# A change to a kernel

A Trainium2 kernel in Tile. Each change is traced through the code before it is run; then its result is given, and at the end why.

## The inputs

From the reference program:

~~~python
D_MODEL = 1024
BATCH = 1
SEQ = 1024
DEPTH = 2
DEC_BATCH = 8
DEC_SEQ = 1
PAST_LEN = 8192
PAGE_SIZE = 128
N_MIXERS = 2
EXPAND = 2
D_INNER = EXPAND * D_MODEL
A_EXPAND_RATIO = 128
A_HEADS = D_MODEL // A_EXPAND_RATIO
A_DK = A_EXPAND_RATIO
A_DV = D_INNER // A_HEADS
A_CHUNK = 64
B_CHUNK = 128
B_GROUPS = 8
B_DG = D_INNER // B_GROUPS
PLE_DIM = 256
N_A = (DEPTH + 1) // 2
N_B = DEPTH // 2
EPS = 1e-6
kernel_name = "hgrn2_chunkmlp_hybrid_step"
_drawn_inputs = setup_inputs
def setup_inputs(seed: int = 0) -> dict:
    key = jax.random.key(seed)
    ks = jax.random.split(key, 24)
    nrm = jax.random.normal
    f32 = jnp.float32
    return {
        "x_prompt": nrm(ks[0], (BATCH, SEQ, D_MODEL), f32),
        "x_sample": nrm(ks[1], (DEC_BATCH, DEC_SEQ, D_MODEL), f32),
        "state_hgrn": nrm(ks[2], (N_A, DEC_BATCH, A_HEADS, A_DK, A_DV), f32),
        "p_prompt": nrm(ks[3], (DEPTH, BATCH, SEQ, PLE_DIM), f32),
        "p_sample": nrm(ks[4], (DEPTH, DEC_BATCH, DEC_SEQ, PLE_DIM), f32),
        "norm_mix": 1.0 + 0.05 * nrm(ks[5], (DEPTH, D_MODEL), f32),
        "w_in_a": nrm(ks[6], (N_A, D_MODEL, 3 * D_INNER), f32) * D_MODEL ** -0.5,
        "lb_logits": nrm(ks[7], (N_A, A_HEADS * A_DK), f32),
        "gnorm_a": 1.0 + 0.05 * nrm(ks[8], (N_A, A_DV), f32),
        "w_out_a": nrm(ks[9], (N_A, D_INNER, D_MODEL), f32) * D_INNER ** -0.5,
        "w_in_b": nrm(ks[10], (N_B, D_MODEL, 3 * D_INNER), f32) * D_MODEL ** -0.5,
        "ln_v_g": 1.0 + 0.05 * nrm(ks[11], (N_B, D_INNER), f32),
        "ln_v_b": 0.02 * nrm(ks[12], (N_B, D_INNER), f32),
        "w_spatial": nrm(ks[13], (N_B, B_GROUPS, B_CHUNK, B_CHUNK), f32) * B_CHUNK ** -0.5,
        "b_spatial": 1.0 + 0.1 * nrm(ks[14], (N_B, B_GROUPS, B_CHUNK), f32),
        "w_out_b": nrm(ks[15], (N_B, D_INNER, D_MODEL), f32) * D_INNER ** -0.5,
        "norm_ple": 1.0 + 0.05 * nrm(ks[16], (DEPTH, D_MODEL), f32),
        "w_ple_gate": nrm(ks[17], (DEPTH, D_MODEL, D_MODEL), f32) * D_MODEL ** -0.5,
        "w_ple_proj": nrm(ks[18], (DEPTH, PLE_DIM, D_MODEL), f32) * PLE_DIM ** -0.5,
        "norm_final": 1.0 + 0.05 * nrm(ks[19], (D_MODEL,), f32),
    }
def setup_inputs(seed=0):
    import zlib
    import numpy as np
    out = dict(_drawn_inputs(seed))
    spreads = {}
    factors = {'ln_v_b': 2.907, 'norm_ple': 5.219}
    for name, (base, spread) in spreads.items():
        noise = np.random.default_rng([zlib.crc32(name.encode()), seed]).standard_normal(out[name].shape)
        drawn = base * np.exp(spread * noise) if base else spread * noise
        out[name] = __import__('jax').numpy.asarray(drawn.astype(out[name].dtype))
    for name, factor in factors.items():
        out[name] = (out[name] * factor).astype(out[name].dtype)
    return out
~~~

## The kernel

This version passes the check below. Parts that the changes do not touch are left out, as marked.

~~~python
from contextlib import ExitStack
import concourse.bass as bass
import concourse.tile as tile
from concourse import mybir
from concourse._compat import with_exitstack
F32 = mybir.dt.float32
F32R = mybir.dt.float32r
I32 = mybir.dt.int32
U8 = mybir.dt.uint8
AF = mybir.ActivationFunctionType
ALU = mybir.AluOpType
PSUM = bass.MemoryType.PSUM
DRAM = bass.MemoryType.DRAM
P = 128
D = 1024
KT = D // P
SEQ = 1024
NS = 8
T = SEQ + NS
DI = 2048
MI = DI // P
NH = 8
DV = 256
PD = 256
EPS = 1e-6
CLAMP = 2.0 ** -26
OFF = (0, 384, 768)
W = (384, 384, 264)
NT = (3, 3, 2)
CH = (0, 1, 2)
class Ticks:
    def __init__(self):
        self.now = 0
        self.procs = []
    def spawn(self, gen, delay=0):
        self.procs.append([self.now + delay, None, gen])
    def tick(self):
        self.now += 1
        for p in list(self.procs):
            self._run(p)
    def _run(self, p):
# ... lines 42 to 54 left out
def trunk_kernel(ctx, tc, xT, st, pT, nrm, wina, lbl, gna, wouta, winb, lng, lnb, lngr, lnbr,
# ... lines 56 to 58 left out
    V, A, G, PE = nc.vector, nc.scalar, nc.gpsimd, nc.tensor
    ctx.enter_context(tc.manual_schedule(engines={mybir.EngineType.PE}))
    tk = Ticks()
    def pool(stack, name, bufs=1, **kw):
        return stack.enter_context(tc.tile_pool(name=name, bufs=bufs, reuse_waits="tile", **kw))
    cp = pool(ctx, "const")
    dram = ctx.enter_context(tc.tile_pool(name="dram", bufs=1, space=DRAM))
    wp = pool(ctx, "wts", 2)
    pp = pool(ctx, "psum", space=PSUM)
    p2 = [None]
    ident = cp.tile([P, P], F32, name="ident")
    ones = cp.tile([P, P], F32, name="ones")
    g32 = cp.tile([P, 5, KT], F32, name="g32")
    oz_h = [dram.tile([P, MI, W[c]], F32, name=f"ozh{c}") for c in CH]
    oz_l = [dram.tile([P, MI, W[c]], F32, name=f"ozl{c}") for c in CH]
    ppd = [[dram.tile([P, T], F32, name=f"ppd{l}_{m}") for m in range(KT)] for l in range(2)]
    order = [("p", 0, 0)]
    for h in range(NH):
        order += [("a", 8 + h), ("a", h), ("a", 16 + 2 * h), ("a", 17 + 2 * h),
                  ("a", 32 + 2 * h), ("a", 33 + 2 * h)]
    order += [("p", 0, 1)]
    order += [("oa", m, f) for m in range(KT) for f in range(2)]
    order += [("g", 0, m) for m in range(KT)]
    order += [("b", MI + m) for m in range(MI)]
    for g in range(8):
        order += [("b", 2 * g), ("b", 2 * g + 1), ("b", 2 * MI + 2 * g), ("b", 2 * MI + 2 * g + 1)]
    order += [("p", 1, 0), ("p", 1, 1)]
    order += [("ob", m, f) for m in range(KT) for f in range(2)]
# ... lines 87 to 89 left out
    def load(n):
# ... lines 91 to 95 left out
        stg = wp.tile([P, 1024], F32, name="wstg")
        hi = wp.tile([P, 1024], F32R, name="whi")
        lo = wp.tile([P, 1024], F32R, name="wlo")
# ... lines 99 to 102 left out
    taken = [0]
    def take(*key):
        n = taken[0]
        assert order[n] == key, (order[n], key)
        load(n)
        load(n + 1)
        taken[0] += 1
        return loaded[n]
    def split(hi, lo, src, eng=V):
        A.copy(hi, src)
        eng.tensor_tensor(lo, src, hi.bitcast(F32), ALU.subtract)
    def mm3(ps, wh, wl, xh, xl, first, last):
        PE.matmul(ps, wh, xh, start=first, stop=False)
        PE.matmul(ps, wh, xl, start=False, stop=False)
        PE.matmul(ps, wl, xh, start=False, stop=last)
    def blk(t, j):
        return t[:, j * P:(j + 1) * P]
    def newton_rsqrt(sp, e, n):
        xh = sp.tile([P, n], F32, name=f"nr_x{n}", bufs=2)
        a = sp.tile([P, n], F32, name=f"nr_a{n}", bufs=2)
        y = sp.tile([P, n], F32, name=f"nr_y{n}", bufs=2)
        V.tensor_scalar(a.bitcast(I32), e.bitcast(I32), 1, None, ALU.logical_shift_right)
        V.tensor_scalar(xh, e, -0.5, None, ALU.mult)
        V.tensor_scalar(y.bitcast(I32), a.bitcast(I32), -1.0, float(0x5F3759DF), ALU.mult, ALU.add)
        for _ in range(3):
            if n == 1:
                V.scalar_tensor_tensor(a, y, xh, y, ALU.mult, ALU.mult)
            else:
                V.tensor_tensor(a, y, y, ALU.mult)
                V.tensor_tensor(a, a, xh, ALU.mult)
            V.scalar_tensor_tensor(y, a, 1.5, y, ALU.add, ALU.mult)
        return y
    def drain(fill=None, per=0):
        while tk.procs:
            for _ in range(per):
                if next(fill, None) is None:
                    fill, per = None, 0
                    break
            tk.tick()
    def accum_sq(sp, ssq, src, first, w, eng=G):
        if first:
            A.activation(ssq, src, AF.Square)
        else:
            sq = sp.tile([P, 384], F32, name="tmp", bufs=4)
            A.activation(sq[:, :w], src, AF.Square)
            eng.tensor_tensor(ssq, ssq, sq[:, :w], ALU.add)
    def norm_sum(sp, ssq, c):
        nt = NT[c]
        cols = nt + (c == 2)
        pss = pp.tile([P, 512], F32, name="pss", tag="po", bufs=1)
        e = sp.tile([P, 3], F32, name="rms_e", bufs=2)
        if c == 2:
            V.memset(e, 1.0)
        for i in range(cols):
            n = min(P, W[c] - i * P)
            PE.matmul(pss[:n, i:i + 1], ssq[:, i * P:i * P + n], ones[:, 0:1], start=True, stop=True)
        V.tensor_scalar(e[:, :nt], pss[:, :nt], D * EPS, None, ALU.add)
        if c == 2:
            V.tensor_scalar(e[:NS, 2:3], pss[:NS, 2:3], D * EPS, None, ALU.add)
        y = newton_rsqrt(sp, e, 3)
        dg = sp.tile([P, 384], F32, name="diag", bufs=1)
        for i in range(cols):
            n = min(P, W[c] - i * P)
            V.tensor_scalar(dg[:n, i * P:i * P + n], ident[:n, :n], y[:n, i:i + 1], None, ALU.mult)
        return dg
    def norm_bc(dg, c):
        pbc = p2[0].tile([P, 512], F32, name="pbc", tag="p2", bufs=2)
        for i in range(NT[c] + (c == 2)):
            n = min(P, W[c] - i * P)
            PE.matmul(pbc[:, i * P:i * P + n], ones[:n, :], dg[:n, i * P:i * P + n], start=True, stop=True)
        return pbc
    def norm_proc(sp, ssq, src, gi, hh, hl, c, d=(2, 2)):
        yield d[0]
        dg = norm_sum(sp, ssq, c)
        yield d[1]
        pbc = norm_bc(dg, c)
        w = W[c]
        for j in range(KT):
            t = sp.tile([P, 384], F32, name="tmp", bufs=4)
            V.scalar_tensor_tensor(t[:, :w], src(j), g32[:, gi, j:j + 1], pbc[:, :w], ALU.mult, ALU.mult)
            split(hh[:, j, :], hl[:, j, :], t[:, :w], V if j % 2 else G)
    def proj(wt, xh, xl, c):
        wh, wl = wt
        ps = pp.tile([P, 512], F32, name="ps_proj", tag="mm", bufs=3)
        for k in range(KT):
            mm3(ps[:, :W[c]], blk(wh, k), blk(wl, k), xh[:, k, :], xl[:, k, :], k == 0, k == KT - 1)
            if k == 3:
                tk.tick()
        return ps
    def load_p(ap, l):
        ph, pl = [], []
        for c in CH:
            stg = ap.tile([P, 2, 384], F32, name="pstg", bufs=2)
            nc.sync.dma_start(stg[:, :, :W[c]], pT[l][:, :, OFF[c]:OFF[c] + W[c]])
            a = ap.tile([P, 2, W[c]], F32R, name=f"ph{c}")
            b = ap.tile([P, 2, W[c]], F32R, name=f"pl{c}")
            split(a, b, stg[:, :, :W[c]])
            ph.append(a)
            pl.append(b)
        return ph, pl
    def pple(l, tp, ph, pl, half, stg):
        wh, wl = take("p", l, half)
        for c in CH:
            for mm in range(4):
                ps = pp.tile([P, 512], F32, name="ps_pple", tag="mm", bufs=3)
                for k in range(2):
                    b = 2 * mm + k
                    mm3(ps[:, :W[c]], blk(wh, b), blk(wl, b), ph[c][:, k, :], pl[c][:, k, :], k == 0, k == 1)
                t = tp.tile([P, 384], F32, name="pple_t", tag=stg[0], bufs=stg[1])
                A.copy(t[:, :W[c]], ps[:, :W[c]])
                nc.sync.dma_start(ppd[l][4 * half + mm][:, OFF[c]:OFF[c] + W[c]], t[:, :W[c]])
                yield 1
    def load_zt(zt, c, hf):
        G.dma_start(zt[c, hf][0], oz_h[c][:, 8 * hf:8 * hf + 8, :].bitcast(F32R))
        G.dma_start(zt[c, hf][1], oz_l[c][:, 8 * hf:8 * hf + 8, :].bitcast(F32R))
    def new_zt():
        return {(0, 0): (hh[0], hl[0]), (0, 1): (hh[1], hl[1]), (2, 0): (hh[2], hl[2])}
    def p_in_act(wp_, l):
        fh = hh[2].rearrange("p k t -> p (k t)")[:, :2 * T].rearrange("p (k t) -> p k t", k=2)
        fl = hl[2].rearrange("p k t -> p (k t)")[:, :2 * T].rearrange("p (k t) -> p k t", k=2)
        for c in CH:
            o = slice(OFF[c], OFF[c] + W[c])
            for k in range(2):
                stg = wp_.tile([P, 384], F32, name="sg", bufs=2)
                nc.sync.dma_start(stg[:, :W[c]], pT[l][:, k, o])
                split(fh[:, k, o], fl[:, k, o], stg[:, :W[c]])
        return ([fh[:, :, OFF[c]:OFF[c] + W[c]] for c in CH], [fl[:, :, OFF[c]:OFF[c] + W[c]] for c in CH])
    ap = pool(ctx, "act")
    def new_act():
        return ([ap.tile([P, KT, W[c]], F32R, name=f"bh{c}") for c in CH],
                [ap.tile([P, KT, W[c]], F32R, name=f"bl{c}") for c in CH])
    sA = ExitStack()
    hh, hl = new_act()
    s0 = ExitStack()
    sp = pool(s0, "n0")
    p2[0] = pool(s0, "p2a", space=PSUM)
    xs = [sp.tile([P, KT, W[c]], F32, name=f"xs{c}") for c in CH]
    def load_x(c):
        for j in range(0, KT, 2):
            nc.sync.dma_start(xs[c][:, j:j + 2, :], xT[:, j:j + 2, OFF[c]:OFF[c] + W[c]])
    load_x(0)
    nc.sync.dma_start(ones, cst[1])
    nc.sync.dma_start(ident, cst[0])
    nc.sync.dma_start(g32, nrm)
    load(0)
    ph, pl = load_p(sp, 0)
    load_x(1)
    load(1)
    load_x(2)
    V.tensor_scalar(g32, g32, 32.0, None, ALU.mult)
    fill = pple(0, sp, ph, pl, 0, ("pple_t", 2))
    def first_norm(c):
        ssq = sp.tile([P, W[c]], F32, name=f"ssq0{c}")
        for j in range(KT):
            accum_sq(sp, ssq, xs[c][:, j, :], j == 0, W[c], V if j % 3 else G)
        yield from norm_proc(sp, ssq, lambda j: xs[c][:, j, :], 0, hh[c], hl[c], c, (6, 4))
    for c in CH:
        tk.spawn(first_norm(c), 8 * c)
    for _ in fill:
        tk.tick()
    drain()
    s0.close()
    wa = pool(sA, "workA")
    pa = pool(sA, "psA", space=PSUM)
    mask = wa.tile([P, 2, 384], U8, name="mask")
    for i in range(2):
        mf = wa.tile([P, 384], F32, name="sg", bufs=2)
        nc.sync.dma_start(mf, msk[:, i, :])
        V.tensor_copy(mask[:, i, :], mf)
    gn16 = wa.tile([P, 2], F32, name="gn16")
    nc.sync.dma_start(gn16, gna)
    V.tensor_scalar(gn16, gn16, 16.0, None, ALU.mult)
    lb = wa.tile([P, 4, NH], F32, name="lb")
    nc.sync.dma_start(lb[:, 0, :], lbl)
    V.tensor_tensor(lb[:, 1, :], lb[:, 0, :], lb[:, 0, :], ALU.subtract)
    A.activation(lb[:, 1, :], lb[:, 1, :], AF.Exp)
    V.reciprocal(lb[:, 2, :], lb[:, 1, :])
    V.tensor_tensor(lb[:, 1, :], lb[:, 1, :], lb[:, 2, :], ALU.mult)
    V.tensor_tensor(lb[:, 2, :], lb[:, 1, :], lb[:, 1, :], ALU.subtract)
    V.tensor_scalar(lb[:, 3, :], lb[:, 2, :], -1.0, 1.0, ALU.mult, ALU.add)
    pC = pa.tile([P, 384], F32, name="pC")
    V.memset(pC, 0.0)
    Am = [wa.tile([P, 384], F32, name=f"Am{i}") for i in range(2)]
    for a in Am:
        G.memset(a, 0.0)
    qm = wa.tile([P, NS, 32], F32, name="qm")
    G.memset(qm, 0.0)
    def head_proj(h, r):
        r.update(f=[], k=[], q=[], vh=[], vl=[], zs=[], S={}, dec={}, oz={})
        wf, wq = take("a", 8 + h), None
        def fk(c):
            w = W[c]
            ps = proj(wf, hh[c], hl[c], c)
            f = wa.tile([P, 384], F32, name="f", bufs=3)
            k = wa.tile([P, 384], F32, name="k", bufs=3)
            A.activation(f[:, :w], ps[:, :w], AF.Sigmoid)
            A.activation(k[:, :w], ps[:, :w], AF.Sigmoid, scale=-1.0)
            A.activation(f[:, :w], f[:, :w], AF.Identity, scale=lb[:, 3, h:h + 1], bias=lb[:, 2, h:h + 1])
            A.activation(k[:, :w], k[:, :w], AF.Copy, scale=lb[:, 3, h:h + 1])
            r["f"].append(f)
            r["k"].append(k)
            tk.tick()
        def qq(c):
            w = W[c]
            ps = proj(wq, hh[c], hl[c], c)
            sg = wa.tile([P, 384], F32, name="sg", bufs=2)
            q = wa.tile([P, 384], F32, name="q", bufs=3)
            A.activation(sg[:, :w], ps[:, :w], AF.Sigmoid)
            V.tensor_tensor(q[:, :w], ps[:, :w], sg[:, :w], ALU.mult)
            r["q"].append(q)
            tk.spawn(decay(h, r, c), DEC[c])
            tk.tick()
        if h == 0:
            wq = take("a", h)
            for c in CH:
                fk(c)
                qq(c)
        else:
            for c in CH:
                fk(c)
            wq = take("a", h)
            for c in CH:
                qq(c)
        for c in CH:
            r["vh"].append(wa.tile([P, NT[c], DV], F32R, name=f"vh{c}"))
            r["vl"].append(wa.tile([P, NT[c], DV], F32R, name=f"vl{c}"))
        r["vs"] = wa.tile([NS, DV], F32, name="vs", bufs=1)
        tk.spawn(sample(h, r), 1)
        tk.spawn(recur(h, r), 1)
        for m in range(2):
            wt = take("a", 16 + 2 * h + m)
            for c in CH:
                w = W[c]
                ps = proj(wt, hh[c], hl[c], c)
                vf = wa.tile([P, 384], F32, name="vf", bufs=2)
                A.copy(vf[:, :w], ps[:, :w])
                tk.spawn(v_token_major(h, r, m, c, vf), 2)
                tk.tick()
        for c in CH:
            r["zs"].append(wa.tile([P, 2, W[c]], F32, name=f"zs{c}"))
        def zz(wt, m, c):
            w = W[c]
            ps = proj(wt, hh[c], hl[c], c)
            sg = wa.tile([P, 384], F32, name="sg", bufs=2)
            A.activation(sg[:, :w], ps[:, :w], AF.Sigmoid)
            V.scalar_tensor_tensor(r["zs"][c][:, m, :], ps[:, :w], gn16[:, m:m + 1], sg[:, :w],
                                   ALU.mult, ALU.mult)
            tk.tick()
            if m == 1:
                r[f"z{c}"] = True
        wz = take("a", 32 + 2 * h)
        if h < NH - 1:
            for c in CH:
                zz(wz, 0, c)
            wz = take("a", 33 + 2 * h)
            for c in CH:
                zz(wz, 1, c)
        else:
            wz1 = take("a", 33 + 2 * h)
            zt.update(new_zt())
            for c in (2, 0, 1):
                zz(wz, 0, c)
                zz(wz1, 1, c)
                if c == 2:
                    r["p"] = p_in_act(wa, 0)
                elif c == 0:
                    load_zt(zt, 0, 0)
            r["done"] = True
    def v_token_major(h, r, m, c, vf):
        pt = pp.tile([P, 3, P], F32, name="pt_v", tag="pt", bufs=1)
        for i in range(NT[c]):
            PE.transpose(pt[:, i, :], vf[:, i * P:(i + 1) * P], ident)
        if c == 2:
            PE.transpose(pt[:NS, 2, :], vf[:, 256:264], ident)
            V.tensor_copy(r["vs"][:, m * P:(m + 1) * P], pt[:NS, 2, :])
        split(r["vh"][c][:, :, m * P:(m + 1) * P], r["vl"][c][:, :, m * P:(m + 1) * P], pt[:, :NT[c], :])
        if m:
            r[f"v{c}"] = True
        return
        yield
    DEC = (3, 7, 11)
    def decay(h, r, c):
# ... lines 385 to 387 left out
        E = wa.tile([P, 384], F32, name="E", bufs=1)
        R = wa.tile([P, 384], F32, name="R", bufs=1)
        X = wa.tile([P, 384], F32, name="X", bufs=1)
        Y = wa.tile([P, 384], F32, name="Y", bufs=1)
# ... lines 392 to 407 left out
        p0 = pp.tile([P, 384], F32, name="p0", tag="pA", bufs=1)
# ... lines 409 to 413 left out
        for lv in (1, 2, 4, 8, 16, 32, 64):
# ... lines 415 to 417 left out
            if lv == 8:
                yield 1
                p8 = pp.tile([P, 384], F32, name="p8", tag="pA", bufs=1)
# ... lines 421 to 437 left out
            tn = wa.tile([P, n], F32, name=f"t{2 * lv}", bufs=2 if lv < 64 else 4)
            V.tensor_tensor(tn, t2[:, :, 0], t2[:, :, 1], ALU.mult)
            tcur = tn[:, :]
        asum = wa.tile([P, 384], F32, name="asum", bufs=1)
        V.tensor_tensor(asum[:, :w], am[:, :w], pC[:, :w], ALU.add)
        ah = wa.tile([P, 384], F32R, name="ah", bufs=2)
        al = wa.tile([P, 384], F32R, name="al", bufs=2)
        split(ah[:, :w], al[:, :w], asum[:, :w])
        qh = wa.tile([P, 384], F32R, name="qh", bufs=2)
        ql_ = wa.tile([P, 384], F32R, name="ql", bufs=2)
        split(qh[:, :w], ql_[:, :w], q[:, :w], G)
        yield 2
        pt = pp.tile([P, 3, P], F32, name="pt_k", tag="pt", bufs=1)
        for i in range(NT[c]):
            PE.transpose(pt[:, i, :], blk(k, i), ident)
        kh = wa.tile([P, 384], F32R, name="kh", bufs=2)
        kl_ = wa.tile([P, 384], F32R, name="kl", bufs=2)
        ptf = pt.rearrange("p a b -> p (a b)")
        split(kh[:, :w], kl_[:, :w], ptf[:, :w])
        yield 2
        r["dec"][c] = (ah, al, qh, ql_, kh, kl_, tcur)
    def out_sum(po, ss):
        on = wa.tile([P, DV], F32, name="on", bufs=6)
        A.copy(on, po)
        junk = wa.tile([P, DV], F32, name="junk", bufs=1)
        A.activation(junk, po, AF.Square, accum_out=ss)
        return on
    def out_scale(ss, n):
        e = wa.tile([P, n], F32, name=f"ss_e{n}", bufs=2)
        V.tensor_scalar(e, ss, DV * EPS, None, ALU.add)
        return newton_rsqrt(wa, e, n)
    def out_transpose(on, y):
        A.activation(on, on, AF.Copy, scale=y)
        pt = pp.tile([P, 2, P], F32, name="pt_o", tag="pt", bufs=1)
        for m in range(2):
            PE.transpose(pt[:, m, :], on[:, m * P:(m + 1) * P], ident)
        return pt
    def recur(h, r):
        S = Sh = Sl = None
        for c in CH:
            yield lambda: c in r["dec"] and r.get(f"v{c}")
            ah, al, qh, ql, kh, kl, t128 = r["dec"][c]
            ss = wa.tile([P, 3], F32, name="ss", bufs=2)
            ons = []
            for i in range(NT[c]):
                n = OFF[c] // P + i
                vh, vl = r["vh"][c][:, i, :], r["vl"][c][:, i, :]
                pd = pa.tile([P, DV], F32, name="pd", bufs=1)
                po = pp.tile([P, DV], F32, name="po", tag="po", bufs=1)
# ... lines 487 to 490 left out
                Sn = wa.tile([P, DV], F32, name="S", bufs=2)
# ... lines 492 to 495 left out
                S = Sn
                if n < 7:
                    Sh = wa.tile([P, DV], F32R, name="Sh", bufs=2)
                    Sl = wa.tile([P, DV], F32R, name="Sl", bufs=2)
                    split(Sh, Sl, S)
                else:
                    nc.sync.dma_start(so_p[h], S)
                ons.append(out_sum(po, ss[:, i:i + 1]))
                yield 2
            tk.spawn(finish(h, r, c, ss, ons), 1)
    def finish(h, r, c, ss, ons):
        n = NT[c]
        y = out_scale(ss[:, :n], n)
        yield 1
        yield lambda: r.get(f"z{c}")
        oz = r["oz"][c] = wa.tile([P, 2, 384], F32, name="oz", bufs=2)
        for i in range(n):
            pt = out_transpose(ons[i], y[:, i:i + 1])
            V.tensor_tensor(oz[:, :, i * P:(i + 1) * P], pt, r["zs"][c][:, :, i * P:(i + 1) * P], ALU.mult)
            yield 1
        if c < 2:
            if h == NH - 1:
                yield lambda: r.get("done")
            spill(h, r, c)
            if h == NH - 1 and c == 0:
                load_zt(zt, 0, 1)
    def spill(h, r, c):
        w = W[c]
        ozh = wa.tile([P, 2, 384], F32R, name="ozh", bufs=1)
        ozl = wa.tile([P, 2, 384], F32R, name="ozl", bufs=1)
        split(ozh[:, :, :w], ozl[:, :, :w], r["oz"][c][:, :, :w], G)
        nc.sync.dma_start(oz_h[c][:, 2 * h:2 * h + 2, :], ozh[:, :, :w].bitcast(F32))
        nc.sync.dma_start(oz_l[c][:, 2 * h:2 * h + 2, :], ozl[:, :, :w].bitcast(F32))
    def sample(h, r):
        q, f, k = r["q"][2], r["f"][2], r["k"][2]
        qs = wa.tile([P, 3, NS], F32, name="qs", bufs=1)
        G.tensor_copy(qs[:, 0, :], f[:, 256:264])
        G.tensor_copy(qs[:, 1, :], k[:, 256:264])
        qmv = qm.rearrange("p (c two) x -> p c (two x)", two=2)
        G.tensor_copy(qmv[:, :, 0:34:33], q[:, 256:264].rearrange("p (c two) -> p c two", two=2))
        Ss = []
        for j in range(2):
            S0 = wa.tile([P, 4, DV], F32, name="S0", bufs=2)
            nc.sync.dma_start(S0, st[h].rearrange("p (c two) v -> p two c v", two=2)[:, j])
            Ss.append(S0)
        yield lambda: r.get("v2")
        vd = dram.tile([NS, DV], F32, name=f"vd{h}")
        nc.sync.dma_start(vd, r["vs"])
        for j in range(2):
            S0 = Ss[j]
            vb = wa.tile([P, 4, DV], F32, name="vb", bufs=1)
            nc.sync.dma_start(vb, vd.rearrange("(c two) v -> two c v", two=2)[j].partition_broadcast(P))
            for c in range(4):
                b = 2 * c + j
                A.activation(S0[:, c, :], S0[:, c, :], AF.Copy, scale=qs[:, 0, b:b + 1])
                V.scalar_tensor_tensor(S0[:, c, :], vb[:, c, :], qs[:, 1, b:b + 1], S0[:, c, :],
                                       ALU.mult, ALU.add)
            nc.sync.dma_start(so_s[h].rearrange("p (c two) v -> p two c v", two=2)[:, j], S0)
        yield 10
        pos = pp.tile([P, DV], F32, name="pos", tag="po", bufs=1)
        for j in range(2):
            for c in range(4):
                PE.matmul(pos[32 * c:32 * c + 32, :], qm[:, 2 * c + j, :], Ss[j][:, c, :],
                          start=j == 0, stop=j == 1)
        ss = wa.tile([P, 1], F32, name="ss1", bufs=1)
        on = out_sum(pos, ss)
        yield 1
        y = out_scale(ss, 1)
        yield 2
        yield lambda: r.get("z2") and 2 in r["oz"]
        pt = out_transpose(on, y)
        oz = r["oz"][2]
        pv = pt.rearrange("p m (c x) -> p m c x", x=32)[:, :, :, 0:2]
        for m in range(2):
            V.tensor_tensor(oz[:, m, 256:264].rearrange("p (c x) -> p c x", x=2), pv[:, m],
                            r["zs"][2][:, m, 256:264].rearrange("p (c x) -> p c x", x=2), ALU.mult)
        yield 5
        spill(h, r, 2)
    zt = {}
    for h in range(NH):
        r = {}
        head_proj(h, r)
    ph, pl = r["p"]
    fill = pple(0, wa, ph, pl, 1, ("vf", 2))
    drain(fill, 2)
    for _ in fill:
        pass
    sA.close()
    hp = pool(ctx, "h", side="right")
    hr = [[hp.tile([P, W[c]], F32, name=f"h{c}_{m}") for m in range(KT)] for c in CH]
    sp = pool(ctx, "small", side="right")
    p2[0] = pool(ctx, "p2b", space=PSUM)
    def new_ssq():
        return [sp.tile([P, W[c]], F32, name=f"ssq{c}", bufs=1) for c in CH]
    def out_phase(key, zt, ssq, first, done):
        with ExitStack() as s:
            zp = pool(s, "oz")
            def load_h(m):
                if first and m < KT:
                    for c in CH:
                        nc.sync.dma_start(hr[c][m], xT[:, m, OFF[c]:OFF[c] + W[c]])
            load_h(0)
            load_h(1)
            for c, hf in ((1, 0), (1, 1), (2, 1)):
                zt[c, hf] = (zp.tile([P, 8, W[c]], F32R, name=f"zh{c}{hf}"),
                             zp.tile([P, 8, W[c]], F32R, name=f"zl{c}{hf}"))
            for c, hf in ((1, 0), (1, 1), (2, 0), (2, 1)):
                load_zt(zt, c, hf)
            for m in range(KT):
                wts = [take(key, m, hf) for hf in range(2)]
                load_h(m + 2)
                for c in CH:
                    ps = pp.tile([P, 512], F32, name="ps_o", tag="mm", bufs=3)
                    for hf in range(2):
                        zh, zl = zt[c, hf]
                        for k in range(8):
                            mm3(ps[:, :W[c]], blk(wts[hf][0], k), blk(wts[hf][1], k), zh[:, k, :], zl[:, k, :],
                                hf == 0 and k == 0, hf == 1 and k == 7)
                            if k % 4 == 3:
                                tk.tick()
                    V.tensor_tensor(hr[c][m], hr[c][m], ps[:, :W[c]], ALU.add)
                    accum_sq(sp, ssq[c], hr[c][m], m == 0, W[c])
                    if m == KT - 1:
                        done(c)
    def ple(l, ep, hh, hl, ssq, done):
        def group(m, c, wg, pj):
            w = W[c]
            pg = proj(wg, hh[c], hl[c], c)
            gt = sp.tile([P, 384], F32, name="tmp", bufs=4)
            A.activation(gt[:, :w], pg[:, :w], AF.Sigmoid)
            V.tensor_tensor(gt[:, :w], gt[:, :w], pj[:, OFF[c]:OFF[c] + w], ALU.mult)
            V.tensor_tensor(hr[c][m], hr[c][m], gt[:, :w], ALU.add)
            accum_sq(sp, ssq[c], hr[c][m], m == 0, w)
            tk.tick()
        def start(m):
            pj = ep.tile([P, T], F32, name="pj", bufs=2)
            nc.sync.dma_start(pj, ppd[l][m])
            return take("g", l, m), pj
        def pair(m):
            a, b = start(m), start(m + 1)
            for c in CH:
                group(m, c, *a)
                group(m + 1, c, *b)
                if m == KT - 2:
                    done(c)
# ... lines 641 to 645 left out
        pair(KT - 2)
    def norm_spawn(c, ssq, gi, act):
        tk.spawn(norm_proc(sp, ssq[c], lambda j: hr[c][j], gi, act[0][c], act[1][c], c))
    ssq = new_ssq()
# ... lines 650 to 657 left out
    hh, hl = hn
    wb = pool(sB, "workB")
    vraw = [dram.tile([P, 8, DV], F32, name=f"vraw{g}") for g in range(8)]
    lg = wb.tile([P, 2, MI], F32, name="lg")
    nc.sync.dma_start(lg[:, 0, :], lng)
    nc.sync.dma_start(lg[:, 1, :], lnb)
    wst = wb.tile([P, 8, P], F32, name="wst")
    nc.sync.dma_start(wst, wsp)
    G.affine_select(wst, wst, [[0, 8], [1, P]], ALU.is_ge, 0.0, base=0, channel_multiplier=-1)
    bspb = wb.tile([P, 8, P], F32, name="bspb")
    nc.sync.dma_start(bspb, bsp.partition_broadcast(P))
    w0 = wb.tile([P, 8, 1], F32, name="w0")
    nc.sync.dma_start(w0, wsp[0, :, 0:1].partition_broadcast(P))
    rw = wb.tile([P, 8, P], F32, name="rw")
    def row_sums():
        for g in range(8):
            pr = pp.tile([P, 512], F32, name="pr", tag="po", bufs=1)
            PE.matmul(pr[:, :P], ones, wst[:, g, :], start=True, stop=True)
            V.tensor_copy(rw[:, g, :], pr[:, :P])
            yield 3
    tk.spawn(row_sums(), 20)
    stats = wb.tile([P, 8, MI, 6], F32, name="stats")
    gvs = wb.tile([P, MI, NS], F32, name="gvs")
    def vgroup(wt, m, c):
        w = W[c]
        ps = proj(wt, hh[c], hl[c], c)
        gv = wb.tile([P, 384], F32, name="gv", bufs=3)
        A.activation(gv[:, :w], ps[:, :w], AF.Gelu_apprx_tanh)
        if c == 2:
            G.tensor_copy(gvs[:, m, :], gv[:, 256:264])
        tk.spawn(vstore(m, c, gv), 2)
        tk.tick()
    def vstore(m, c, gv):
        pt = pp.tile([P, 3, P], F32, name="pt_g", tag="pt", bufs=1)
        for i in range(NT[c]):
            PE.transpose(pt[:, i, :], gv[:, i * P:(i + 1) * P], ident)
        gt = wb.tile([P, 3, P], F32, name="gtok", bufs=2)
        A.copy(gt[:, :NT[c], :], pt[:, :NT[c], :])
        n0 = OFF[c] // P
        for i in range(NT[c]):
            V.bn_stats(stats[:, n0 + i, m, :], gt[:, i, :])
        nc.sync.dma_start(vraw[m // 2][:, n0:n0 + NT[c], (m % 2) * P:(m % 2 + 1) * P], gt[:, :NT[c], :])
        return
        yield
# ... lines 702 to 706 left out
        wt = take("b", MI + m)
        for c in CH:
            vgroup(wt, m, c)
    mv = wb.tile([P, 8, 2], F32, name="mv")
    ss_ = wb.tile([P, MI, NS], F32, name="ss_")
    ln = {}
    def layer_norm():
        for n in range(8):
            V.bn_aggr(mv[:, n, :], stats[:, n].rearrange("p m s -> p (m s)"))
        ve = wb.tile([P, 8], F32, name="ve")
        V.tensor_scalar(ve, mv[:, :, 1], EPS, None, ALU.add)
        ln["rstd"] = newton_rsqrt(wb, ve, 8)
        sv = wb.tile([P, MI, NS], F32, name="sv")
        sx = wb.tile([P, MI, NS], F32, name="sx")
        s1 = wb.tile([P, NS], F32, name="s1")
        se = wb.tile([P, 8], F32, name="se")
        def reduce(src):
            V.tensor_reduce(s1, src.rearrange("p m b -> p b m"), mybir.AxisListType.X, ALU.add)
        def total():
            pr = pp.tile([P, 512], F32, name="pr", tag="po", bufs=1)
            PE.matmul(pr[:, :NS], ones, s1, start=True, stop=True)
            return pr
# ... lines 729 to 738 left out
        sr_e = wb.tile([P, 8], F32, name="sr_e")
        V.tensor_scalar(sr_e, pr[:, :NS], 1.0 / DI, EPS, ALU.mult, ALU.add)
        srs = newton_rsqrt(wb, sr_e, 8)
        bc = lambda col: col.rearrange("p (m o) -> p m o", o=1).broadcast_to([P, MI, NS])
        V.tensor_tensor(sx, sx, srs.rearrange("p (o b) -> p o b", o=1).broadcast_to([P, MI, NS]), ALU.mult)
        V.tensor_tensor(sx, sx, bc(lg[:, 0, :]), ALU.mult)
        V.tensor_tensor(sv, sx, bc(lg[:, 1, :]), ALU.add)
        nc.sync.dma_start(cv_s, sv)
        for g in range(8):
            V.tensor_scalar(ss_[:, 2 * g:2 * g + 2, :], sv[:, 2 * g:2 * g + 2, :], w0[:, g, 0:1],
                            bspb[:, g, 0:1], ALU.mult, ALU.add)
    tk.spawn(layer_norm(), 4)
    def spatial(g, mm, c, vn, u, wt, bt):
        m = 2 * g + mm
        w, nt, n0 = W[c], NT[c], OFF[c] // P
        pss = p2[0].tile([P, 3, P], F32, name="psp", tag="p2", bufs=2)
        for i in range(nt):
            PE.matmul(pss[:, i, :], vn[:, n0 + i, mm * P:(mm + 1) * P], wst[:, g, :], start=True, stop=True)
        s = wb.tile([P, 384], F32, name="s", bufs=2)
        V.scalar_tensor_tensor(s[:, :nt * P].rearrange("p (n t) -> p n t", t=P), pss[:, :nt, :],
                               lg[:, 0, m:m + 1],
                               bt.rearrange("p (o t) -> p o t", o=1).broadcast_to([P, nt, P]),
# ... lines 761 to 763 left out
        G.tensor_tensor(s[:, :w], s[:, :w], u[:, :w], ALU.mult)
        ps = proj(wt, hh[c], hl[c], c)
        sg = wb.tile([P, 384], F32, name="sg", bufs=2)
        A.activation(sg[:, :w], ps[:, :w], AF.Sigmoid)
        V.tensor_tensor(sg[:, :w], sg[:, :w], ps[:, :w], ALU.mult)
        V.tensor_tensor(s[:, :w], s[:, :w], sg[:, :w], ALU.mult)
        yh = wb.tile([P, 384], F32R, name="yh", bufs=2)
        yl = wb.tile([P, 384], F32R, name="yl", bufs=2)
        split(yh[:, :w], yl[:, :w], s[:, :w])
        nc.sync.dma_start(oz_h[c][:, m, :], yh[:, :w].bitcast(F32))
        nc.sync.dma_start(oz_l[c][:, m, :], yl[:, :w].bitcast(F32))
        tk.tick()
    for g in range(8):
        us = [[None] * 3, [None] * 3]
        for mm in range(2):
            wt = take("b", 2 * g + mm)
            for c in CH:
                ps = proj(wt, hh[c], hl[c], c)
                u = wb.tile([P, 384], F32, name="u", bufs=6)
                A.activation(u[:, :W[c]], ps[:, :W[c]], AF.Gelu_apprx_tanh)
                us[mm][c] = u
                tk.tick()
        vn = wb.tile([P, 8, DV], F32, name="vn", bufs=2)
        nc.sync.dma_start(vn, vraw[g])
        for n in range(8):
            V.tensor_scalar(vn[:, n, :], vn[:, n, :], mv[:, n, 0:1], ln["rstd"][:, n:n + 1], ALU.subtract, ALU.mult)
        gb = wb.tile([P, 2, DV], F32, name="gb", bufs=2)
        nc.sync.dma_start(gb[:, 0, :], lngr[g].partition_broadcast(P))
        nc.sync.dma_start(gb[:, 1, :], lnbr[g].partition_broadcast(P))
        cv = wb.tile([P, DV], F32, name="cv", bufs=2)
# ... lines 794 to 796 left out
        def bias(mm):
            bt = wb.tile([P, P], F32, name="bt", bufs=2)
            V.scalar_tensor_tensor(bt, rw[:, g, :], lg[:, 1, 2 * g + mm:2 * g + mm + 1], bspb[:, g, :],
                                   ALU.mult, ALU.add)
            return take("b", 2 * MI + 2 * g + mm), bt
        if g < 7:
            for mm in range(2):
                wz = bias(mm)
                for c in CH:
                    spatial(g, mm, c, vn, us[mm][c], *wz)
        else:
            wz = bias(0), bias(1)
            zt = new_zt()
            for c in (2, 0, 1):
                for mm in range(2):
                    spatial(g, mm, c, vn, us[mm][c], *wz[mm])
                if c == 2:
                    ph, pl = p_in_act(wb, 1)
                elif c == 0:
                    load_zt(zt, 0, 0)
            load_zt(zt, 0, 1)
    for half in range(2):
        for _ in pple(1, wb, ph, pl, half, ("gv", 3)):
            tk.tick()
    sB.close()
    ssq3 = new_ssq()
    act3 = new_act()
    out_phase("ob", zt, ssq3, False, lambda c: norm_spawn(c, ssq3, 3, act3))
    with ExitStack() as sE:
        ep = pool(sE, "end")
        ssq4 = new_ssq()
        def final(c):
            yield 1
            dg = norm_sum(sp, ssq4[c], c)
            yield 2
            pbc = norm_bc(dg, c)
            for j in range(KT):
                t = ep.tile([P, 384], F32, name="yt", bufs=4)
                V.scalar_tensor_tensor(t[:, :W[c]], hr[c][j], g32[:, 4, j:j + 1], pbc[:, :W[c]],
                                       ALU.mult, ALU.mult)
                nc.sync.dma_start(yT[:, j, OFF[c]:OFF[c] + W[c]], t[:, :W[c]])
        ple(1, ep, act3[0], act3[1], ssq4, lambda c: tk.spawn(final(c)))
        drain()
def kernel(**inputs):
    import numpy as np
# ... lines 842 to 847 left out
    def fm(a):
        return cc(a.T.reshape(a.shape[1] // P, P, a.shape[0]).transpose(1, 0, 2))
    def vec(a):
        return cc(a.reshape(-1, P).T)
    def wtiles(w):
        K, M = w.shape
        return cc(w.reshape(K // P, P, M // P, P).transpose(2, 1, 0, 3).reshape(M // P, P, K))
    x = np.concatenate([i["x_prompt"].reshape(SEQ, D), i["x_sample"].reshape(NS, D)])
    pt = [fm(np.concatenate([i["p_prompt"][l].reshape(SEQ, PD), i["p_sample"][l].reshape(NS, PD)]))
          for l in range(2)]
# ... lines 858 to 861 left out
    msk = np.stack([np.tile(m0, (1, 3)), np.tile(m1, (1, 3))], axis=1).astype(np.float32)
    def wo(w):
        t = wtiles(w)
        return cc(t.reshape(KT, P, 2, 1024).transpose(0, 2, 1, 3))
    def wpj(w):
        t = wtiles(w)
        return cc(t.reshape(2, 4, P, 2 * P).transpose(0, 2, 1, 3).reshape(2, P, 1024))
# ... lines 869 to 875 left out
        gna=vec(i["gnorm_a"][0]),
# ... lines 877 to 888 left out
        msk=cc(msk),
# ... lines 890 to 894 left out
    for n, a in arrays.items():
        feed["in_" + n] = a
        args.append(nc.dram_tensor("in_" + n, a.shape, _mybir.dt.from_np(a.dtype), kind="ExternalInput").ap())
    for n, s in outs.items():
        args.append(nc.dram_tensor("out_" + n, s, _mybir.dt.float32, kind="ExternalOutput").ap())
# ... lines 900 to 910 left out
~~~

## The check

Each version is built for the chip and then run in the instruction-level simulator with its race detector on. The run must end, and the outputs must be finite and agree with the reference within bounds. A version can fail by a data race, a semaphore race, a deadlock, NaN or inf, wrong values, a read of memory that it has not written, or a refusal by the build. The simulator fills memory that was never written with NaN and refuses most reads of bytes that still belong to an earlier tile. Tile gives a tile its slot at its first write; tiles of one tag take their slots in the order in which the code first writes them, while other ready work may be reordered; a deadlock over slots is found when the kernel is built.

## Change 1, to the kernel above

~~~diff
--- before.py
+++ after.py
@@ -24,6 +24,8 @@
 PD = 256
 EPS = 1e-6
 CLAMP = 2.0 ** -26
+PRI = 400
+FILL0 = 8
 OFF = (0, 384, 768)
 W = (384, 384, 264)
 NT = (3, 3, 2)
@@ -69,8 +71,7 @@
     ident = cp.tile([P, P], F32, name="ident")
     ones = cp.tile([P, P], F32, name="ones")
     g32 = cp.tile([P, 5, KT], F32, name="g32")
-    oz_h = [dram.tile([P, MI, W[c]], F32, name=f"ozh{c}") for c in CH]
-    oz_l = [dram.tile([P, MI, W[c]], F32, name=f"ozl{c}") for c in CH]
+    ozd = [dram.tile([P, MI, W[c]], F32, name=f"ozd{c}") for c in CH]
     ppd = [[dram.tile([P, T], F32, name=f"ppd{l}_{m}") for m in range(KT)] for l in range(2)]
     order = [("p", 0, 0)]
     for h in range(NH):
@@ -173,7 +174,8 @@
         return pbc
     def norm_proc(sp, ssq, src, gi, hh, hl, c, d=(2, 2)):
         yield d[0]
-        dg = norm_sum(sp, ssq, c)
+        with tc.high_priority(offset=PRI):
+            dg = norm_sum(sp, ssq, c)
         yield d[1]
         pbc = norm_bc(dg, c)
         w = W[c]
@@ -212,9 +214,12 @@
                 A.copy(t[:, :W[c]], ps[:, :W[c]])
                 nc.sync.dma_start(ppd[l][4 * half + mm][:, OFF[c]:OFF[c] + W[c]], t[:, :W[c]])
                 yield 1
-    def load_zt(zt, c, hf):
-        G.dma_start(zt[c, hf][0], oz_h[c][:, 8 * hf:8 * hf + 8, :].bitcast(F32R))
-        G.dma_start(zt[c, hf][1], oz_l[c][:, 8 * hf:8 * hf + 8, :].bitcast(F32R))
+    def load_zt(tp, zt, c, hf):
+        zh, zl = zt[c, hf]
+        for k in range(0, 8, 2):
+            stg = tp.tile([P, 2, 384], F32, name="zstg", bufs=2)
+            nc.sync.dma_start(stg[:, :, :W[c]], ozd[c][:, 8 * hf + k:8 * hf + k + 2, :])
+            split(zh[:, k:k + 2, :], zl[:, k:k + 2, :], stg[:, :, :W[c]])
     def new_zt():
         return {(0, 0): (hh[0], hl[0]), (0, 1): (hh[1], hl[1]), (2, 0): (hh[2], hl[2])}
     def p_in_act(wp_, l):
@@ -233,6 +238,7 @@
                 [ap.tile([P, KT, W[c]], F32R, name=f"bl{c}") for c in CH])
     sA = ExitStack()
     hh, hl = new_act()
+    fq = pool(sA, "fkq")
     s0 = ExitStack()
     sp = pool(s0, "n0")
     p2[0] = pool(s0, "p2a", space=PSUM)
@@ -255,24 +261,8 @@
         ssq = sp.tile([P, W[c]], F32, name=f"ssq0{c}")
         for j in range(KT):
             accum_sq(sp, ssq, xs[c][:, j, :], j == 0, W[c], V if j % 3 else G)
-        yield from norm_proc(sp, ssq, lambda j: xs[c][:, j, :], 0, hh[c], hl[c], c, (6, 4))
-    for c in CH:
-        tk.spawn(first_norm(c), 8 * c)
-    for _ in fill:
-        tk.tick()
-    drain()
-    s0.close()
-    wa = pool(sA, "workA")
-    pa = pool(sA, "psA", space=PSUM)
-    mask = wa.tile([P, 2, 384], U8, name="mask")
-    for i in range(2):
-        mf = wa.tile([P, 384], F32, name="sg", bufs=2)
-        nc.sync.dma_start(mf, msk[:, i, :])
-        V.tensor_copy(mask[:, i, :], mf)
-    gn16 = wa.tile([P, 2], F32, name="gn16")
-    nc.sync.dma_start(gn16, gna)
-    V.tensor_scalar(gn16, gn16, 16.0, None, ALU.mult)
-    lb = wa.tile([P, 4, NH], F32, name="lb")
+        yield from norm_proc(sp, ssq, lambda j: xs[c][:, j, :], 0, hh[c], hl[c], c, (4, 3))
+    lb = fq.tile([P, 4, NH], F32, name="lb")
     nc.sync.dma_start(lb[:, 0, :], lbl)
     V.tensor_tensor(lb[:, 1, :], lb[:, 0, :], lb[:, 0, :], ALU.subtract)
     A.activation(lb[:, 1, :], lb[:, 1, :], AF.Exp)
@@ -280,6 +270,58 @@
     V.tensor_tensor(lb[:, 1, :], lb[:, 1, :], lb[:, 2, :], ALU.mult)
     V.tensor_tensor(lb[:, 2, :], lb[:, 1, :], lb[:, 1, :], ALU.subtract)
     V.tensor_scalar(lb[:, 3, :], lb[:, 2, :], -1.0, 1.0, ALU.mult, ALU.add)
+    def fk(h, r, wt, c):
+        w = W[c]
+        ps = proj(wt, hh[c], hl[c], c)
+        f = fq.tile([P, 384], F32, name="f", bufs=3)
+        k = fq.tile([P, 384], F32, name="k", bufs=3)
+        A.activation(f[:, :w], ps[:, :w], AF.Sigmoid)
+        A.activation(k[:, :w], ps[:, :w], AF.Sigmoid, scale=-1.0)
+        A.activation(f[:, :w], f[:, :w], AF.Identity, scale=lb[:, 3, h:h + 1], bias=lb[:, 2, h:h + 1])
+        A.activation(k[:, :w], k[:, :w], AF.Copy, scale=lb[:, 3, h:h + 1])
+        r["f"].append(f)
+        r["k"].append(k)
+        tk.tick()
+    def qq(h, r, wt, c):
+        w = W[c]
+        ps = proj(wt, hh[c], hl[c], c)
+        sg = fq.tile([P, 384], F32, name="sg", bufs=2)
+        q = fq.tile([P, 384], F32, name="q", bufs=3)
+        A.activation(sg[:, :w], ps[:, :w], AF.Sigmoid)
+        V.tensor_tensor(q[:, :w], ps[:, :w], sg[:, :w], ALU.mult)
+        r["q"].append(q)
+        tk.tick()
+    def new_head():
+        return dict(f=[], k=[], q=[], vh=[], vl=[], zs=[], dec={}, oz={})
+    for c in CH:
+        tk.spawn(first_norm(c), 4 * c)
+    for i, _ in enumerate(fill):
+        tk.tick()
+        if i == FILL0:
+            break
+    r0 = new_head()
+    wf, wq = take("a", 8), take("a", 0)
+    for c in CH:
+        fk(0, r0, wf, c)
+        qq(0, r0, wq, c)
+        for i, _ in enumerate(fill):
+            tk.tick()
+            if i == 3:
+                break
+    for _ in fill:
+        pass
+    assert not tk.procs
+    s0.close()
+    wa = pool(sA, "workA")
+    pa = pool(sA, "psA", space=PSUM)
+    mask = wa.tile([P, 2, 384], U8, name="mask")
+    for i in range(2):
+        mf = fq.tile([P, 384], F32, name="sg", bufs=2)
+        nc.sync.dma_start(mf, msk[:, i, :])
+        V.tensor_copy(mask[:, i, :], mf)
+    gn16 = wa.tile([P, 2], F32, name="gn16")
+    nc.sync.dma_start(gn16, gna)
+    V.tensor_scalar(gn16, gn16, 16.0, None, ALU.mult)
     pC = pa.tile([P, 384], F32, name="pC")
     V.memset(pC, 0.0)
     Am = [wa.tile([P, 384], F32, name=f"Am{i}") for i in range(2)]
@@ -288,41 +330,17 @@
     qm = wa.tile([P, NS, 32], F32, name="qm")
     G.memset(qm, 0.0)
     def head_proj(h, r):
-        r.update(f=[], k=[], q=[], vh=[], vl=[], zs=[], S={}, dec={}, oz={})
-        wf, wq = take("a", 8 + h), None
-        def fk(c):
-            w = W[c]
-            ps = proj(wf, hh[c], hl[c], c)
-            f = wa.tile([P, 384], F32, name="f", bufs=3)
-            k = wa.tile([P, 384], F32, name="k", bufs=3)
-            A.activation(f[:, :w], ps[:, :w], AF.Sigmoid)
-            A.activation(k[:, :w], ps[:, :w], AF.Sigmoid, scale=-1.0)
-            A.activation(f[:, :w], f[:, :w], AF.Identity, scale=lb[:, 3, h:h + 1], bias=lb[:, 2, h:h + 1])
-            A.activation(k[:, :w], k[:, :w], AF.Copy, scale=lb[:, 3, h:h + 1])
-            r["f"].append(f)
-            r["k"].append(k)
-            tk.tick()
-        def qq(c):
-            w = W[c]
-            ps = proj(wq, hh[c], hl[c], c)
-            sg = wa.tile([P, 384], F32, name="sg", bufs=2)
-            q = wa.tile([P, 384], F32, name="q", bufs=3)
-            A.activation(sg[:, :w], ps[:, :w], AF.Sigmoid)
-            V.tensor_tensor(q[:, :w], ps[:, :w], sg[:, :w], ALU.mult)
-            r["q"].append(q)
-            tk.spawn(decay(h, r, c), DEC[c])
-            tk.tick()
-        if h == 0:
-            wq = take("a", h)
+        if h:
+            wt = take("a", 8 + h)
             for c in CH:
-                fk(c)
-                qq(c)
+                fk(h, r, wt, c)
+            wt = take("a", h)
+            for c in CH:
+                qq(h, r, wt, c)
+                tk.spawn(decay(h, r, c), DEC[c])
         else:
             for c in CH:
-                fk(c)
-            wq = take("a", h)
-            for c in CH:
-                qq(c)
+                tk.spawn(decay(h, r, c), 4 * c)
         for c in CH:
             r["vh"].append(wa.tile([P, NT[c], DV], F32R, name=f"vh{c}"))
             r["vl"].append(wa.tile([P, NT[c], DV], F32R, name=f"vl{c}"))
@@ -343,7 +361,7 @@
         def zz(wt, m, c):
             w = W[c]
             ps = proj(wt, hh[c], hl[c], c)
-            sg = wa.tile([P, 384], F32, name="sg", bufs=2)
+            sg = fq.tile([P, 384], F32, name="sg", bufs=2)
             A.activation(sg[:, :w], ps[:, :w], AF.Sigmoid)
             V.scalar_tensor_tensor(r["zs"][c][:, m, :], ps[:, :w], gn16[:, m:m + 1], sg[:, :w],
                                    ALU.mult, ALU.mult)
@@ -364,9 +382,9 @@
                 zz(wz, 0, c)
                 zz(wz1, 1, c)
                 if c == 2:
-                    r["p"] = p_in_act(wa, 0)
+                    r["p"] = p_in_act(fq, 0)
                 elif c == 0:
-                    load_zt(zt, 0, 0)
+                    load_zt(wa, zt, 0, 0)
             r["done"] = True
     def v_token_major(h, r, m, c, vf):
         pt = pp.tile([P, 3, P], F32, name="pt_v", tag="pt", bufs=1)
@@ -466,8 +484,7 @@
         e = wa.tile([P, n], F32, name=f"ss_e{n}", bufs=2)
         V.tensor_scalar(e, ss, DV * EPS, None, ALU.add)
         return newton_rsqrt(wa, e, n)
-    def out_transpose(on, y):
-        A.activation(on, on, AF.Copy, scale=y)
+    def out_transpose(on):
         pt = pp.tile([P, 2, P], F32, name="pt_o", tag="pt", bufs=1)
         for m in range(2):
             PE.transpose(pt[:, m, :], on[:, m * P:(m + 1) * P], ident)
@@ -506,11 +523,13 @@
     def finish(h, r, c, ss, ons):
         n = NT[c]
         y = out_scale(ss[:, :n], n)
-        yield 1
+        for i in range(n):
+            A.activation(ons[i], ons[i], AF.Copy, scale=y[:, i:i + 1])
+        yield 2
         yield lambda: r.get(f"z{c}")
         oz = r["oz"][c] = wa.tile([P, 2, 384], F32, name="oz", bufs=2)
         for i in range(n):
-            pt = out_transpose(ons[i], y[:, i:i + 1])
+            pt = out_transpose(ons[i])
             V.tensor_tensor(oz[:, :, i * P:(i + 1) * P], pt, r["zs"][c][:, :, i * P:(i + 1) * P], ALU.mult)
             yield 1
         if c < 2:
@@ -518,14 +537,10 @@
                 yield lambda: r.get("done")
             spill(h, r, c)
             if h == NH - 1 and c == 0:
-                load_zt(zt, 0, 1)
+                load_zt(wa, zt, 0, 1)
     def spill(h, r, c):
         w = W[c]
-        ozh = wa.tile([P, 2, 384], F32R, name="ozh", bufs=1)
-        ozl = wa.tile([P, 2, 384], F32R, name="ozl", bufs=1)
-        split(ozh[:, :, :w], ozl[:, :, :w], r["oz"][c][:, :, :w], G)
-        nc.sync.dma_start(oz_h[c][:, 2 * h:2 * h + 2, :], ozh[:, :, :w].bitcast(F32))
-        nc.sync.dma_start(oz_l[c][:, 2 * h:2 * h + 2, :], ozl[:, :, :w].bitcast(F32))
+        nc.sync.dma_start(ozd[c][:, 2 * h:2 * h + 2, :], r["oz"][c][:, :, :w])
     def sample(h, r):
         q, f, k = r["q"][2], r["f"][2], r["k"][2]
         qs = wa.tile([P, 3, NS], F32, name="qs", bufs=1)
@@ -561,9 +576,10 @@
         on = out_sum(pos, ss)
         yield 1
         y = out_scale(ss, 1)
+        A.activation(on, on, AF.Copy, scale=y)
         yield 2
         yield lambda: r.get("z2") and 2 in r["oz"]
-        pt = out_transpose(on, y)
+        pt = out_transpose(on)
         oz = r["oz"][2]
         pv = pt.rearrange("p m (c x) -> p m c x", x=32)[:, :, :, 0:2]
         for m in range(2):
@@ -573,7 +589,7 @@
         spill(h, r, 2)
     zt = {}
     for h in range(NH):
-        r = {}
+        r = new_head() if h else r0
         head_proj(h, r)
     ph, pl = r["p"]
     fill = pple(0, wa, ph, pl, 1, ("vf", 2))
@@ -590,6 +606,7 @@
     def out_phase(key, zt, ssq, first, done):
         with ExitStack() as s:
             zp = pool(s, "oz")
+            sz = pool(s, "zstg")
             def load_h(m):
                 if first and m < KT:
                     for c in CH:
@@ -600,7 +617,7 @@
                 zt[c, hf] = (zp.tile([P, 8, W[c]], F32R, name=f"zh{c}{hf}"),
                              zp.tile([P, 8, W[c]], F32R, name=f"zl{c}{hf}"))
             for c, hf in ((1, 0), (1, 1), (2, 0), (2, 1)):
-                load_zt(zt, c, hf)
+                load_zt(sz, zt, c, hf)
             for m in range(KT):
                 wts = [take(key, m, hf) for hf in range(2)]
                 load_h(m + 2)
@@ -754,7 +771,7 @@
         pss = p2[0].tile([P, 3, P], F32, name="psp", tag="p2", bufs=2)
         for i in range(nt):
             PE.matmul(pss[:, i, :], vn[:, n0 + i, mm * P:(mm + 1) * P], wst[:, g, :], start=True, stop=True)
-        s = wb.tile([P, 384], F32, name="s", bufs=2)
+        s = wb.tile([P, 384], F32, name="s", bufs=4)
         V.scalar_tensor_tensor(s[:, :nt * P].rearrange("p (n t) -> p n t", t=P), pss[:, :nt, :],
                                lg[:, 0, m:m + 1],
                                bt.rearrange("p (o t) -> p o t", o=1).broadcast_to([P, nt, P]),
@@ -767,11 +784,7 @@
         A.activation(sg[:, :w], ps[:, :w], AF.Sigmoid)
         V.tensor_tensor(sg[:, :w], sg[:, :w], ps[:, :w], ALU.mult)
         V.tensor_tensor(s[:, :w], s[:, :w], sg[:, :w], ALU.mult)
-        yh = wb.tile([P, 384], F32R, name="yh", bufs=2)
-        yl = wb.tile([P, 384], F32R, name="yl", bufs=2)
-        split(yh[:, :w], yl[:, :w], s[:, :w])
-        nc.sync.dma_start(oz_h[c][:, m, :], yh[:, :w].bitcast(F32))
-        nc.sync.dma_start(oz_l[c][:, m, :], yl[:, :w].bitcast(F32))
+        nc.sync.dma_start(ozd[c][:, m, :], s[:, :w])
         tk.tick()
     for g in range(8):
         us = [[None] * 3, [None] * 3]
@@ -813,8 +826,8 @@
                 if c == 2:
                     ph, pl = p_in_act(wb, 1)
                 elif c == 0:
-                    load_zt(zt, 0, 0)
-            load_zt(zt, 0, 1)
+                    load_zt(wb, zt, 0, 0)
+            load_zt(wb, zt, 0, 1)
     for half in range(2):
         for _ in pple(1, wb, ph, pl, half, ("gv", 3)):
             tk.tick()
@@ -827,7 +840,8 @@
         ssq4 = new_ssq()
         def final(c):
             yield 1
-            dg = norm_sum(sp, ssq4[c], c)
+            with tc.high_priority(offset=PRI):
+                dg = norm_sum(sp, ssq4[c], c)
             yield 2
             pbc = norm_bc(dg, c)
             for j in range(KT):
~~~

### Trace

1. Hunks in order.
 - Constants `PRI = 400`, `FILL0 = 8`.
 - DRAM: `oz_h`/`oz_l` become one F32 `ozd[c]`, `[P, MI, W[c]]`.
 - `norm_proc` and `final`: `norm_sum` under `tc.high_priority`; PSUM tag `po`.
 - `load_zt(tp, ...)`: staging `zstg` `[P,2,384]` bufs 2, sync DMA, then `split` into `zh`/`zl`.
 - New pool `fq` in `sA`, holding `lb`, `f`, `k`, `q`, `sg`; `first_norm` delays (4, 3).
 - `fk`, `qq`, `new_head` hoisted. Head 0's f, k and q projections are interleaved with the first `pple`; weights tags `wstg`/`whi`/`wlo`, PSUM tag `mm`.
 - `head_proj`: head 0 only spawns `decay`; `zz`'s `sg` and `p_in_act(fq, 0)` move to `fq`.
 - `out_transpose` loses its scaling, which moves to `finish` and `sample`.
 - `spill` is one DMA per head and chunk; `ozh`/`ozl` tiles go.
 - `out_phase` gains pool `sz`; `spatial` has `s` bufs 4, no `yh`/`yl`.

2. DRAM rename. `spill` writes `ozd[c][:, 2h:2h+2, :]` from `r["oz"][c][:, :, :w]`, both F32. `load_zt` reads k-pairs 0-1, 2-3, 4-5, 6-7 of half `hf`, so half 0 is heads 0 to 3 and half 1 heads 4 to 7. In `spatial`, `ozd[c][:, m, :]` gets row m for all sixteen m. For c = 2, `oz` columns 0:256 come from `finish` and 256:264 from `sample` before `spill(h, r, 2)`. Every byte read has a writer under the new name.

3. `load_zt` operands. `stg[:, :, :W[c]]` is `[128,2,W]` F32; `split` runs `A.copy` to F32R and a V subtract in SBUF. These are the shapes of `load_p`'s split. Legal.

4. Scaling move. `finish` scales `ons[i]` with `y[:, i:i+1]` right after `out_scale`, before the transpose. `sample` scales `on` with the `[P,1]` y. Each tile is scaled once, and `on` has bufs 6. The values are unchanged.

5. Tick arithmetic for the first norms. `spawn(first_norm(c), 4 * c)` starts chunks near ticks 0, 4 and 8, with `norm_sum` 4 later and `norm_bc` 3 after that: about 7, 11 and 15, one more for a first-tick start (`_run` is left out). The fill loop ticks for i = 0..8, nine ticks. `fk(0)` therefore comes after chunk 0's `hh[0]` is emitted. `fk` and `qq` give four ticks per chunk (one in `proj`, one at the end), plus three fill ticks, so `fk(1)` begins at tick 16, after all three norms. `assert not tk.procs` is reached at about tick 24. Does the projection read an unwritten `hh`? No, by these counts.

6. Fill arithmetic. `pple` yields once per (c, mm): 3 × 4 = 12 groups. The first loop takes i = 0..8, so 9 groups, and breaks at `if i == FILL0`. The generator object `fill` is still bound, so it stays open. Groups 10, 11 and 12 (c = 2, mm = 1, 2, 3) remain. They are emitted in the loop after `qq(0, r0, wq, 0)`, since that loop allows four and only three are left.

7. Which weights do those groups read? `wh, wl = take("p", l, half)` is evaluated once, at the first `next`, so groups 10 to 12 read the tiles of `load(0)`.

8. Weight slots. `wp = pool(ctx, "wts", 2)`, and `whi`, `wlo`, `wstg` in `load` name no `bufs`, so each tag has two slots. The lines of `load` around them are left out, but the allocations are printed. Calls in order: `load(0)`, `load(1)` explicitly; `take("p",0,0)` asks for 0 and 1 again; `take("a", 8)` (n = 1) asks for 1 and 2; `take("a", 0)` (n = 2) asks for 2 and 3. The returned `wf` is load 1 and `wq` is load 2.
 - `whi`: load 0 in slot 0, load 1 in slot 1, load 2 needs a slot when both are held.

9. Can load 2 get one? Slot 0 is released after every accessor of load 0's tile, including the matmuls of groups 10 to 12. Slot 1 is released after every accessor of load 1, including `fk(0, r0, wf, 2)`, later still. So load 2's first write waits for group 12's matmuls at the earliest.

10. PE order. `tc.manual_schedule(engines={mybir.EngineType.PE})` keeps PE in the traced order, and the tick machinery depends on that. PE's sequence is groups 1-9, `fk(0)` with load 1, `qq(0)` with load 2, groups 10-12 with load 0. The `qq(0)` matmuls wait for load 2; load 2 waits for groups 10-12; those stand behind `qq(0)` on PE. That is a cycle.

11. Would the cycle vanish if PE could let groups 10-12 pass? Both use PSUM tag `mm` with bufs 3: `ps_proj` of `qq(0)` is first written before `ps_pple` of group 10 in the code. Tiles of one tag are first written in code order, so group 10 still cannot start before `qq(0)`'s first matmul, which reads `wq`. The Trainium skill's TensorE page also states that matmuls start and complete in program order, so the hardware offers no escape.

12. Did the earlier version have the same three-live pattern? There, `for _ in fill: tk.tick()` exhausted all twelve groups before `take("a", 8)`, so load 0 had no accessor after load 2's request. Its head 0 held `wf` and `wq` (loads 1 and 2) while load 3 waited, but load 3 is used only after both are finished on PE. `out_phase` likewise holds two and defers the third. Only the new interleaving needs loads 0, 1 and 2 at once.

13. Can a later trip rescue it? With c = 1 and 2 `fill` is already exhausted, but these trips come after the blocked `qq(0)`. `FILL0` = 8 rather than 11 is what leaves groups outstanding.

14. Remaining places, briefly.
 - `lb` is written by the DMA and V/ACT lines, now before `fk`; `ident`, `ones`, `g32` are unaffected.
 - `sg` in `fq` has bufs 2, and each user finishes before two more take slots.
 - `zstg` in `wa` is 2 × 2 × 384 × 4 = 6144 bytes per partition, matching the removed `ozh` plus `ozl` (3072 each). In `wb`, `zstg` 6144 plus two more `s` 3072 replace `yh`/`yl` 6144. `sz` adds 6144 in `out_phase`; the total cannot be formed from the printed lines.
 - `fq` is opened before `n0` and closed with `sA`, so the stack nests.
 - `high_priority` surrounds `norm_sum`, whose PE part stays in manual order.

15. Weighing. The slot cycle of steps 8 to 11 is certain on every schedule, and a deadlock over slots is found when the kernel is built, before any value is computed. The doubt left is the hidden part of `load`, though the two-slot tags are printed. The forecast is a deadlock: `qq(0)` waits on the third `whi`/`wlo` tile while the last three `pple` groups behind it hold the first.

Verdict before the run: it deadlocks (chance of passing: 6 in 100).

### Result

The version deadlocked.

~~~text
DeadlockException: Deadlock detected!
Tile whi_411 (needed by I-414, InstTensorCopy from kernel.py::101) is waiting for a slot of tag 'whi' (without tag= or offset=, a tile's tag is its name) of pool 'wts' (bufs=2); all of that tag's slots are held by whi_119, whi_147.
Tile wstg_764 (needed by I-767, InstDMACopy from kernel.py::100) is waiting for a slot of tag 'wstg' (without tag= or offset=, a tile's tag is its name) of pool 'wts' (bufs=2); all of that tag's slots are held by wstg_410, wstg_416.
If the tiles on a line above must be live at the same time, raise bufs= for their tag or give some of them another tag.
  line 914, in kernel: with _tile.TileContext(nc) as tc:
~~~

## Trying a fix

Steps 8 to 10 found it: `whi_411` is load 2, `whi_119` and `whi_147` are loads 0 and 1; `wstg_764` waits behind blocked loads 2 and 3. Groups 10 to 12 must precede `qq(0)` on PE, which needs no third weight slot.

~~~diff
--- before.py
+++ after.py
@@ -304,9 +304,9 @@
     for c in CH:
         fk(0, r0, wf, c)
-        qq(0, r0, wq, c)
         for i, _ in enumerate(fill):
             tk.tick()
             if i == 3:
                 break
+        qq(0, r0, wq, c)
     for _ in fill:
         pass
~~~

PE now runs nine groups, `fk` of chunk 0 with load 1, the last three groups with load 0, then `qq` with load 2, so load 0 ends before load 2 is read. `fk` of chunk 1 still starts at tick 16. No space is added. The main risk is a fault hidden until now: head 0 spawns `decay` only four ticks apart against single-slot tags, and the space totals rest on left-out lines. Chance of passing: 66 in 100.

The patched version passed the check.

The pass bears out that the order of `fk`, the last three groups, then `qq` on PE removes the cycle, and that the space totals fit; the patched version was not run on a chip. The patch cures the fault with no added slot. It gives up running those groups behind `qq(0)`; the trailing `for _ in fill` with `pass` finds nothing, as in the version before the patch. Matching message names to loads rests on the left-out lines of `load`. The head 0 `decay` spacing raised no fault.

## Why change 1 failed

Rule, from the code and the message: where `tc.manual_schedule` keeps PE in traced order and PE reads all of these tiles, the last PE readers of at least one tile that holds a slot must come on PE before the first PE reader of the tile that waits for it.

The kernel before the change was protected because `for _ in fill` ran to the end before the first `take("a", 8 + h)`.

On a chip. The build stops while the instructions are being ordered, so no program exists and nothing reaches a chip.

The trace in hindsight. The forecast of a deadlock was right. Steps 6 to 10 decided it, and they hold.

Step 8 listed `wstg` but did not follow it; the message adds it as a consequence. The rest of `load` and `_run` stayed unseen, so step 5's tick counts and step 8's slot use rested partly on them. The message settles the slot question: two holders, one waiter. The space total that step 14 could not form is settled for the check by the patched version, which keeps `fq`, `sz` and `zstg` and passes.

To carry over. When a change interleaves two streams that draw tiles from one tag with few slots, and the engine that reads all of these tiles has its order fixed as traced, list for each new tile which older tiles hold the slots and check that the last readers of at least one of them on that engine come earlier than the new tile's first reader there. A generator stopped part-way still counts as a reader to come.
